# A change to a kernel

A Trainium2 kernel in raw Bass. Each change is traced through the code before it is run; then its result is given, and at the end why.

## The inputs

From the reference program:

~~~python
D_MODEL = 1024
BATCH = 1
SEQ = 512
DEPTH = 1
CHUNK = 64
N_PREV_CHUNKS = 8
BAND_CHUNKS = N_PREV_CHUNKS + 1
N_HEADS = 16
HEAD_DIM = 64
D_ATTN = N_HEADS * HEAD_DIM
D_CONV = D_MODEL
CONV_WIDTH = 3
MAX_REL = 256
D_FF = 4 * D_MODEL
N_BRANCHES = 2
EPS = 1e-6
NEG_INF = -1e30
DEPTH_2 = 2
F32 = jnp.float32
N_MIXERS = 4
GRID_W = 64
MEM_LEN = 256
NORM_EPS = 1e-6
ATT_HEADS = 16
ATT_KV_HEADS = 4
ATT_HEAD_DIM = D_MODEL // ATT_HEADS
ATT_Q_W = ATT_HEADS * ATT_HEAD_DIM
ATT_KV_W = ATT_KV_HEADS * ATT_HEAD_DIM
ROPE_THETA = 10000.0
WINDOW = 128
ATT_BLOCK = 128
NA_ROWS_MAX = 8
NA_COLS = 16
NA_QCOLS = 16
NA_KCOLS = NA_QCOLS + NA_COLS
X_HEADS = 4
X_HEAD_DIM = 128
X_W = X_HEADS * X_HEAD_DIM
HG_KEY_DIM = 128
HG_HEADS = D_MODEL // HG_KEY_DIM
HG_VAL_DIM = D_MODEL // HG_HEADS
HG_W = HG_HEADS * HG_KEY_DIM
HG_CHUNK = 16
SSM_INNER = 2 * D_MODEL
SSM_HEAD_DIM = 64
SSM_HEADS = SSM_INNER // SSM_HEAD_DIM
SSM_GROUPS = 8
SSM_HEADS_PER_GROUP = SSM_HEADS // SSM_GROUPS
def setup_inputs(seed=0):
    out = dict(first_inputs(seed))
    for name, value in second_inputs(seed + 1).items():
        if name != "x":
            out[name + "_2"] = value
    return out
def setup_inputs(seed=0):
    import zlib
    import numpy as np
    out = dict(_drawn_inputs(seed))
    spreads = {}
    factors = {'q_norm_g': 8.0,
     'k_norm_g': 8.0,
     'conv_b': 4.901,
     'b_gate': 8.0,
     'mem_norm_g_2': 4.602,
     'a_sink_2': 8.0,
     'b_lb_logits_2': 60.632,
     'ffn_conv_b_2': 4.283,
     'b_norm_g_2': 8.0}
    for name, (base, spread) in spreads.items():
        noise = np.random.default_rng([zlib.crc32(name.encode()), seed]).standard_normal(out[name].shape)
        drawn = base * np.exp(spread * noise) if base else spread * noise
        out[name] = jnp.asarray(drawn.astype(out[name].dtype))
    for name, factor in factors.items():
        out[name] = (out[name] * factor).astype(out[name].dtype)
    return out
~~~

## The kernel

This version passes the check below. Parts that the changes do not touch are left out, as marked.

~~~python
from contextlib import ExitStack, contextmanager
import numpy as np
import concourse.bass as bass
from concourse import mybir
F32 = mybir.dt.float32
F32R = mybir.dt.float32r
ALU = mybir.AluOpType
ACT = mybir.ActivationFunctionType
P = 128
T = 512
D = 1024
DT = D // P
# ... lines 13 to 18 stand in the diff
HEADS, HEAD_DIM, CHUNK, MAX_REL = 16, 64, 64, 256
FF1 = 4 * D
HALF = FF1 // P // 2
AHEAD = 3
P_BUFS = AHEAD + 2
EXT_W = 640
MEM = 256
KV_HEADS = 4
X_HEADS = 4
FF2 = 2816 // P
HG_HEADS, HG_CHUNK = 8, 16
CHUNKS = T // HG_CHUNK
# ... lines 31 to 40 left out
for _name, _n in [
    ("norm1_g", 8), ("norm2_g", 8), ("q_g", 1), ("k_g", 1), ("conv_w", 24), ("conv_b", 8), ("b_gate", 16),
# ... lines 43 to 61 left out
MASK_W = _at
class Stage:
    def __init__(self, name, cbs, kt, first_slot, first_cb, prev):
# ... lines 65 to 68 left out
        self.free = None
    def made(self, c):
        if self.lead and isinstance(c, int) and c < BANKS:
            return self.first_slot + BANKS * self.kt // SLOT_TILES
        if self.kt % SLOT_TILES == 0:
            return c * (self.kt // SLOT_TILES) + self.first_slot + self.kt // SLOT_TILES
        return self.first_slot + ((c + 1) * self.kt - 1) // SLOT_TILES + 1
    def bank(self, c):
        return (self.first_cb + c) % BANKS
# ... lines 78 to 85 left out
    def __call__(self, ins, sem=None):
        sem = self.own if sem is None else sem
# ... lines 88 to 99 left out
        before = dict(self.count)
# ... lines 101 to 119 left out
class Joined:
    def __init__(self, first, tiles, second):
        self.first, self.tiles, self.second = first, tiles, second
    def __getitem__(self, index):
        _, k, cols = index
        return self.first[:, k, cols] if k < self.tiles else self.second[:, k - self.tiles, cols]
# ... lines 126 to 130 left out
def build(nc, stream, x_in, mem_in, consts_in, rope_in, params_in, masks_in, ext_in, out):
# ... lines 132 to 141 left out
    with ExitStack() as ctx:
        def sem(name):
            return ctx.enter_context(nc.semaphore(name))
        KB = 1024
# ... lines 146 to 151 left out
        x_res = sb("x_res", [DT, T], 48 * KB)
        h_hi = sb("h_hi", [DT, T], 64 * KB, F32R)
        h_lo = sb("h_lo", [DT, T], 80 * KB, F32R)
# ... lines 155 to 199 left out
        mem_k = [ar(f"mem_k{i}", [X_HEADS, MEM], 80 + 8 * i) for i in range(2)]
        mem_v = [ar(f"mem_v{i}", [MEM // P, X_HEADS * P], 84 + 8 * i) for i in range(2)]
# ... lines 202 to 204 left out
        o_hi3 = Joined(ar("o_hi_x", [X_HEADS, T], 24, F32R), X_HEADS, sb("o_hi_heads", [HG_HEADS, T], 80 * KB, F32R))
# ... lines 206 to 208 left out
        xq = ar("xq", [X_HEADS, T], 48)
        probs2 = ar("probs2", [P_BUFS, T], 56)
        probs2_t = ar("probs2_t", [2, T], 66)
        y_all = sb("y_all", [DT, T], 64 * KB)
# ... lines 213 to 215 left out
        masks_f32 = ar("masks_f32", [MASK_W], 0)
        hg_in = [ar(f"hg_in{i}", [5, T], 24 + 10 * i) for i in range(2)]
        hg_v = ar("hg_v", [BLOCKS, P], 44)
        (hg_key_f, hg_key_b, hg_qd_f, hg_qd_b, hg_grow_f, hg_grow_b, hg_qb_f, hg_qb_b) = [
            ar(n, [T], 46 + 2 * i) for i, n in enumerate(
                ["hg_key_f", "hg_key_b", "hg_qd_f", "hg_qd_b", "hg_grow_f", "hg_grow_b", "hg_qb_f", "hg_qb_b"])]
        hg_s_f, hg_s_b, hg_ke_f, hg_ke_b = [ar(n, [BLOCKS, P], 62 + 2 * i) for i, n in enumerate(
# ... lines 223 to 233 left out
            return consts[:, c:c + n]
        def param(name, i=0):
            c = PARAM_COLS[name]
            if isinstance(i, int):
                return params[:, c + i:c + i + 1]
            return params[:, bass.ds(i + c, 1)]
        acc = [ctx.enter_context(nc.psum_tensor(f"acc{i}", [P, T], F32)) for i in range(BANKS)]
        ps_s = [ctx.enter_context(nc.psum_tensor(f"ps_s{i}", [P, T], F32)) for i in range(2)]
# ... lines 242 to 249 stand in the diff
        bias_in = [sem(f"bias_in{i}") for i in range(2)]
        hi_made = sem("hi_made")
        split_made = sem("split_made")
        slot_done = sem("slot_done")
        for s in stages.values():
            s.free = sem(f"free_{s.name}")
        dve_own = sem("dve_own")
        setup_done = sem("setup_done")
# ... lines 258 to 267 left out
        y_sq = sem("y_sq")
        y_sq_used = sem("y_sq_used")
# ... lines 270 to 311 left out
        for h in range(HEADS):
# ... lines 313 to 321 left out
            for t in range(BLOCKS):
                lo, hi = max(0, t - 1), min(BLOCKS, t + 2)
                m = CONST_COLS["win_mask"] + (lo - t + 1) * P
                units_win.append(Unit(
                    q=q_win[off:off + HEAD_DIM, h // 2, t * P:(t + 1) * P], k=k_win[off:off + HEAD_DIM, kv // 2, lo * P:hi * P],
                    width=(hi - lo) * P, bias=consts[:, m:m + (hi - lo) * P], scale=1.0, sink=(param("sink", h), small["neg_sink"][:, h:h + 1]),
# ... lines 328 to 330 left out
        for layer in range(2):
            for h in range(X_HEADS):
# ... lines 333 to 338 left out
        CONV_TILES = stages["conv"].cbs * DT // len(units1)
        conv_turn = lambda c: ((c + 1) * DT - 1) // CONV_TILES + 1
        XQ_FIRST, XQ_TILES = 13, 3
        xq_turn = lambda c: ((c - XQ_FIRST + 1) * DT - 1) // XQ_TILES + 1
        MEM_INPUT = xq_turn(stages["a_in"].cbs - 1)
        MEM_SUMS = MEM_INPUT + DT // 2 + 1
        MEM_LEAD = [MEM_INPUT + 1 + k for k in range(4)] + [MEM_SUMS, MEM_SUMS, MEM_SUMS + 1, MEM_SUMS + 2]
        MEM_FIRST, MEM_TILES = MEM_LEAD[-1] + 2, 3
        mem_turn = lambda c: MEM_FIRST + ((c - BANKS + 1) * DT - 1) // MEM_TILES + 1
# ... lines 348 to 367 stand in the diff
                    sp.dma_start(w_raw[:, s, :], stream[bass.ds(it * RING + s, 1)].rearrange("a p n -> p (a n)"))\
                        .then_inc(loaded[s], 16)
            for i in range(0, DT, 2):
                sp.wait_ge(x_ready, 3 * DT + i + 2)
                sp.dma_start(out[:, i:i + 2, :], x_res[:, i:i + 2, :]).then_inc(stored, 16)
            sp.wait_ge(stored, 16 * DT // 2)
        @block.gpsimd
        def _(pool):
            def split(it, s):
                pool.wait_ge(loaded[s], it * 16 + 16)
                if not isinstance(it, int):
                    pool.wait_ge(slot_done, it * RING + (s + 1 - RING))
# ... lines 380 to 392 left out
        def lagged(cbs, first, upto):
            plan, nxt = {}, 0
            for c in range(first, cbs + 1):
# ... lines 396 to 400 left out
        def _(pe):
            n = {"sq": 0, "y": 0, "rms": 0, "v": 0, "rope": 0, "unit": 0, "o": 0, "h": 0}
# ... lines 403 to 407 left out
            def three_passes(st, ps, s, t, x_hi, x_lo, k, cols):
# ... lines 409 to 412 left out
                if t == SLOT_TILES - 1:
                    mm.then_inc(slot_done, 1)
            def bank_free(st, c):
                if isinstance(c, int) and c < BANKS:
                    if st.prev is not None:
                        pe.wait_ge(st.prev.free, st.prev.cbs - BANKS + c + 1)
                else:
                    pe.wait_ge(st.free, c - (BANKS - 1))
            def products(st, it, body, j, x_hi, x_lo, cols=T, ready=None):
                bank_free(st, it * body + j)
                for k in range(st.kt):
# ... lines 424 to 428 left out
                    three_passes(st, acc[st.bank(j)][:, 0:cols], (st.first_slot + tile // SLOT_TILES) % RING,
                                 tile % SLOT_TILES, x_hi, x_lo, k, cols)
            def lead_step(st, k, x_hi, x_lo, cols=T):
                for c in range(BANKS):
# ... lines 433 to 437 left out
                    three_passes(st, acc[st.bank(c)][:, 0:cols], (st.first_slot + tile // SLOT_TILES) % RING,
# ... lines 439 to 445 left out
            def block_tiles(st, first, end, x_hi, x_lo, cols=T):
                for tile in range(first, end):
                    c, k = divmod(tile, st.kt)
                    if k == 0:
                        bank_free(st, c)
                    if tile % SLOT_TILES == 0:
                        pe.wait_ge(split_made, st.first_slot + tile // SLOT_TILES + 1)
                    three_passes(st, acc[st.bank(c)][:, 0:cols], (st.first_slot + tile // SLOT_TILES) % RING,
                                 tile % SLOT_TILES, x_hi, x_lo, k, cols)
            def block_at(st, c, x_hi, x_lo):
                block_tiles(st, c * st.kt, (c + 1) * st.kt, x_hi, x_lo)
# ... lines 457 to 466 left out
            def waits_for(sem_, first):
                return lambda k: pe.wait_ge(sem_, first + k + 1)
            def sum_square(i, tiles, ones, cols=T, sq=square):
# ... lines 470 to 472 left out
                pe.wait_ge(sq_ready, n["sq"] + 1)
                nc.tensor.matmul(ps_t[:, 0:cols], ones, sq[:, n["sq"] % sq.shape[1], 0:cols],
                                 start=(i == 0), stop=(i == tiles - 1)).then_inc(sq_used, 1)
                n["sq"] += 1
# ... lines 477 to 479 left out
            def transpose_v(st, c, src, blocks=BLOCKS):
                n["v"] += 1
                take_t(v_ready, n["v"])
                pe.wait_ge(st.free, c + 1)
                for b in range(blocks):
                    mm = nc.tensor.transpose(ps_t[:, b * P:(b + 1) * P], src[:, b * P:(b + 1) * P], const("ident"))
                mm.then_inc(vt_done, 1)
            def rotate(st, i):
                take_t(rope_done, i + 1)
                pe.wait_ge(st.free, i + 1)
                src = q_win[:, i, :] if i < DT else k_win[:, i - DT, :]
                nc.tensor.matmul(ps_t[:], const("rot"), src, start=True, stop=True).then_inc(rope_rot, 1)
            def attention(units, p, p_t, also):
# ... lines 493 to 500 left out
                def turn(i):
# ... lines 502 to 504 left out
                    src = p[:, (u0 + i) % P_BUFS, :]
                    for b in range(u.width // P):
                        mm = nc.tensor.transpose(ps_t[:, b * P:(b + 1) * P], src[:, b * P:(b + 1) * P], const("ident"))
# ... lines 508 to 523 left out
                for i in range(len(units)):
                    scores(i + AHEAD + 1)
                    turn(i)
                    if i:
                        weigh(i - 1)
                    for work in also.get(i, []):
                        work()
                weigh(len(units) - 1)
                n["unit"] += len(units)
# ... lines 533 to 539 stand in the diff
            plan = lagged(st.cbs, BANKS, 2 * DT)
            for c in range(BANKS, st.cbs):
                block_at(st, c, h_hi, h_lo)
                for i in plan[c]:
                    sum_square(0, 1, const("pair_ones"))
                if c > 2 * DT:
                    transpose_v(st, c - 1, v_feat[:, (c - 1) % 2, :])
            transpose_v(st, st.cbs - 1, v_feat[:, (st.cbs - 1) % 2, :])
            pe.wait_ge(v_ready, n["v"])
            pe.wait_ge(qk_ready, 2 * DT)
            conv_st = stages["conv"]
            attention(units1, probs, probs_t, {
                i: [lambda i=i: block_tiles(conv_st, CONV_TILES * i, CONV_TILES * (i + 1), h_hi, h_lo)] for i in range(len(units1))})
            looped(stages["gate"], 4, h_hi, h_lo)
            st = stages["proj"]
            def proj(it):
                first = isinstance(it, int)
                for j in range(4):
                    if j % 2 == 0:
                        products(st, it, 4, j, o_hi1, o_lo1, ready=waits_for(o_ready, 0) if first and j == 0 else None)
                    else:
                        products(st, it, 4, j, y_hi, y_lo, ready=waits_for(y_ready, 0) if first and j == 1 else None)
# ... lines 562 to 564 left out
            looped(stages["out"], 4, h_hi, h_lo, ready=waits_for(m_ready, 0))
            for half in range(2):
                looped(stages[f"up{half}"], 4, h_hi, h_lo, ready=waits_for(h_ready, n["h"]),
                       then=input_norm if half == 0 else None)
                looped(stages[f"down{half}"], 4, u_hi, u_lo, ready=waits_for(u_ready, half * HALF))
# ... lines 570 to 583 left out
            def conv_mlp(layer):
                looped(stages[f"ffn_in{layer}"], 4, h_hi, h_lo, ready=waits_for(h_ready, n["h"]), then=input_norm)
                n["h"] += DT
                st = stages[f"ffn_out{layer}"]
                for c in range(st.cbs):
                    if c == 0:
                        products(st, 0, st.cbs, 0, hid_hi, hid_lo, ready=waits_for(hid_ready, layer * FF2))
                    else:
                        block_at(st, c, hid_hi, hid_lo)
                post_norm()
            def mixer_out(st, x_hi):
                for c in range(BANKS, st.cbs):
                    block_at(st, c, x_hi, o_lo2)
                post_norm()
            st = stages["a_in"]
            lead(st, h_hi, h_lo, waits_for(h_ready, n["h"]), input_norm)
            n["h"] += DT
            plan = lagged(XQ_FIRST, BANKS, 10)
            for c in range(BANKS, XQ_FIRST):
                block_at(st, c, h_hi, h_lo)
# ... lines 604 to 612 left out
            def mem_lead(k):
                pe.wait_ge(h_ready, 3 * DT + k + 1)
                lead_step(mem_st, k, h_hi, h_lo, MEM)
            also = {i: [] for i in range(len(units_win) + len(units_x[0]))}
            first_xq, end_xq = XQ_FIRST * DT, st.cbs * DT
            for i, a in enumerate(range(first_xq, end_xq, XQ_TILES)):
                also[i].append(lambda a=a: block_tiles(st, a, min(a + XQ_TILES, end_xq), h_hi, h_lo))
# ... lines 620 to 625 left out
            for i in range((mem_st.cbs - BANKS) * DT // MEM_TILES):
                first = BANKS * DT + MEM_TILES * i
                also[MEM_FIRST + i].append(lambda first=first: block_tiles(mem_st, first, first + MEM_TILES, h_hi, h_lo, MEM))
            def mem_ready():
                pe.wait_ge(stages["a_in"].free, stages["a_in"].cbs)
                pe.wait_ge(mem_st.free, mem_st.cbs)
# ... lines 632 to 636 left out
            for k, turn_ in enumerate(A_OUT_TURNS):
                also[X_FIRST + turn_].append(lambda k=k: out_lead(k))
            n["h"] += DT
            attention(units_win + units_x[0], probs2, probs2_t, also)
            st = out_st
            for k in range(len(A_OUT_TURNS), st.kt):
                out_lead(k)
            mixer_out(st, o_hi2)
            conv_mlp(0)
# ... lines 646 to 655 stand in the diff
            def out_lead(k):
# ... lines 657 to 665 stand in the diff
                def own(d, bank, at):
                    for b in range(BLOCKS):
                        mm = nc.tensor.matmul(bank[:, at + b * P:at + (b + 1) * P], key[d][:, b * P:(b + 1) * P],
                                              qd[d][:, b * P:(b + 1) * P], start=True, stop=True)
                    return mm
                def level(d, i, bank, at):
                    half = HG_CHUNK << i
                    for b in range(BLOCKS):
                        cols = slice(b * P, (b + 1) * P)
                        if i == 0:
                            k_ = rest[:, d, cols]
                            q_ = qd[d][:, cols].rearrange("p (s x t) -> p s x t", x=2, t=half)[:, :, 1 - d, :]
                        else:
                            k_, q_ = hg_level_k[d][:, i - 1, cols], hg_level_q[d][:, i - 1, b * P // 2:(b + 1) * P // 2]
                        mm = nc.tensor.matmul(bank[:, at + b * P // 2:at + (b + 1) * P // 2], k_, q_, start=True, stop=True)
                    return mm
                if part == 0:
# ... lines 683 to 689 left out
                else:
                    pe.wait_ge(hg_s, 3 * h + part)
                    if part == 1:
# ... lines 693 to 704 left out
            def head_updates(h, d):
                bank = ps_s[1 - d]
# ... lines 707 to 709 left out
                for b in range(BLOCKS - 1):
                    src = b + d
                    mm = nc.tensor.matmul(bank[:, b * P:(b + 1) * P], [hg_ke_f, hg_ke_b][d][:, src, :], hg_v[:, src, :],
                                          start=True, stop=True)
                mm.then_inc(hg_u, 1)
            def head_out(h):
                pe.wait_ge(hg_chain, h + 1)
                pe.wait_ge(o_taken, n["o"])
                for b in range(BLOCKS):
                    cols = slice(b * P, (b + 1) * P)
# ... lines 720 to 724 left out
                    for i, (left, right) in enumerate(parts):
# ... lines 726 to 729 left out
            for h in range(HG_HEADS):
                head_in(h + 1, 0)
                if h:
                    head_updates(h - 1, 1)
                head_in(h + 1, 1)
                if h:
                    head_out(h - 1)
                transpose_v(st, X_HEADS + 5 * h + 1, hg_in[h % 2][:, 1, :])
                head_in(h + 1, 2)
                if h:
                    sum_square(0, 1, const("ones"), sq=ffn_tmp[:, 0:1, :])
                else:
                    head_in(1, 3)
                    head_in(1, 4)
                head_scores(h, 0)
                head_keys(h, 0)
                if h:
                    head_in(h + 1, 3)
                head_scores(h, 1)
                head_keys(h, 1)
                if h:
                    head_in(h + 1, 4)
                head_scores(h, 2)
                head_updates(h, 0)
            head_updates(HG_HEADS - 1, 1)
            out_lead(10)
            head_out(HG_HEADS - 1)
            sum_square(0, 1, const("ones"), sq=ffn_tmp[:, 0:1, :])
# ... lines 758 to 761 left out
        def _(act):
            n = {"sq": 0, "y": 0, "rms": 0, "unit": 0}
            def squared(src, cols=T, sq=square):
                bufs = sq.shape[1]
                if n["sq"] >= bufs:
                    act.wait_ge(sq_used, n["sq"] - bufs + 1)
                nc.scalar.activation(sq[:, n["sq"] % bufs, 0:cols], src, ACT.Square).then_inc(sq_ready, 1)
                n["sq"] += 1
            def post_norm(st, sq=square):
                for i in range(DT):
                    if i < 2:
# ... lines 773 to 780 stand in the diff
                act.wait_ge(summed, sums)
                if n["rms"]:
                    act.wait_ge(rms_used, n["rms"])
                nc.scalar.activation(dst[:, 0:cols], ps_t[:, 0:cols], ACT.Sqrt, scale=scale, bias=eps).then_inc(rms_ready, 1)
                n["rms"] += 1
            def norm(src, sem_, first, cols=T, sq=square):
                for i in range(DT):
                    act.wait_ge(sem_, first + i + 1)
                    squared(src[:, i, 0:cols], cols, sq)
                root(n["sq"], 1.0 / D, small["eps_d"][:], cols)
            def attention(units, p, p_t, also):
# ... lines 792 to 805 left out
                def take(i):
                    u, b = units[i], (u0 + i) % 2
                    act.wait_ge(pt_made, u0 + i + 1)
                    if u0 + i >= 2:
                        act.wait_ge(pv_done, u0 + i - 1)
                    nc.scalar.activation(p_t[:, b, 0:u.width], ps_t[:, 0:u.width], ACT.Copy).then_inc(pt_ready, 1)
# ... lines 812 to 819 left out
                    load_bias(0)
                    load_bias(BLOCKS)
                for i in range(AHEAD):
                    exps(i)
                for i in range(len(units)):
                    take(i)
                    exps(i + AHEAD)
                    if i in also:
                        also[i]()
# ... lines 829 to 835 stand in the diff
            for c in range(2 * DT + 1):
                if c < 2 * DT:
                    act.wait_ge(st.free, c + 1)
                    squared(qk[:, c, :])
                if c:
                    root(DT + c, 1.0, small["eps_q"][:])
            act.wait_ge(setup_done, 2)
            nc.scalar.activation(small["lb_exp"][:], small["lb_exp"][:], ACT.Exp).then_inc(setup_act, 1)
            attention(units1, probs, probs_t, {})
            for c in range(2 * DT):
                act.wait_ge(stages["gate"].free, c + 1)
                nc.scalar.activation(gates[:, c, :], gates[:, c, :], ACT.Tanh, scale=0.5,
                                     bias=small["half_gate_b"][:, c:c + 1]).then_inc(gate_ready, 1)
            norm(x_res, stages["out"].free, 0)
# ... lines 850 to 857 left out
            norm(x_res, stages["down1"].free, 0)
            def mem_squares(tiles):
                for i in tiles:
# ... lines 861 to 863 left out
            also[MEM_SUMS] = lambda: root(n["sq"], 1.0 / D, small["eps_d"][:], MEM)
            attention(units_win + units_x[0], probs2, probs2_t, also)
            post_norm(stages["a_out"])
            norm(x_res, x_ready, 0)
            gelus(0)
            post_norm(stages["ffn_out0"], sq=ffn_tmp)
            norm(x_res, x_ready, DT)
# ... lines 871 to 873 left out
            def head_act(h, j, func, done):
                if 0 <= h < HG_HEADS:
                    act.wait_ge(st.free, X_HEADS + 5 * h + j + 1)
                    t_ = hg_in[h % 2][:, j, :]
                    nc.scalar.activation(t_, t_, func).then_inc(done, 1)
            def head_in(h):
                for j in (2, 3):
                    head_act(h, j, ACT.Sigmoid, hg_sig)
                head_act(h, 0, ACT.Silu, hg_silu_q)
                head_act(h - 1, 4, ACT.Silu, hg_silu_g)
            def head_square(h):
                act.wait_ge(hg_o, h + 1)
                squared(ps_o[:], sq=ffn_tmp[:, 0:1, :])
            def head_root():
                root(n["sq"], 1.0 / P, small["eps_v"][:], dst=ffn_tmp[:, 1, :])
# ... lines 889 to 893 left out
            head_in(0)
            for h in range(HG_HEADS):
# ... lines 896 to 899 left out
                for d, (qd, grow) in enumerate([(hg_qd_f, hg_grow_f), (hg_qd_b, hg_grow_b)]):
# ... lines 901 to 904 left out
                for d, way in enumerate("fb"):
# ... lines 906 to 917 left out
                head_in(h + 1)
                head_keys(h, 1)
            head_square(HG_HEADS - 1)
            head_root()
            post_norm(stages["b_out"])
            norm(x_res, x_ready, 2 * DT)
            gelus(1)
            post_norm(stages["ffn_out1"], sq=ffn_tmp)
        @block.vector
        def _(dve):
            step = Order(dve, dve_own)
            n = {"y": 0, "rms": 0, "v": 0, "unit": 0, "sink": 0, "vbuf": 0}
            def split(src, hi, lo, sem_, gain=None):
                step.wait()
                if gain is None:
                    step(nc.vector.tensor_copy(hi, src))
                    step.wait()
                    step(nc.vector.tensor_tensor(lo, src, f32(hi), ALU.subtract), sem_)
                else:
                    step(nc.vector.tensor_scalar(hi, src, gain, None, ALU.mult))
                    step.wait()
                    step(nc.vector.scalar_tensor_tensor(lo, src, gain, f32(hi), ALU.mult, ALU.subtract), sem_)
            def invert_rms(dst, src=rms, cols=T):
# ... lines 941 to 943 left out
                step(nc.vector.reciprocal(dst[:, 0:cols], src[:, 0:cols]), rms_used)
            def layer_input(src, gain, cols=T, tiles=range(DT)):
                for i in tiles:
                    split(src[:, i, 0:cols], h_hi[:, i, 0:cols], h_lo[:, i, 0:cols], h_ready, gain(i))
            def add_norm(gain, next_gain=None):
# ... lines 949 to 956 left out
                for i in range(DT):
                    step.wait()
                    t_ = normed[:, i % 2, :]
                    step(nc.vector.scalar_tensor_tensor(t_, y_all[:, i, :], gain(i), ps_o[:], ALU.mult, ALU.mult),
                         o_taken if i == DT - 1 else None)
                    step.wait()
                    step(nc.vector.tensor_tensor(x_res[:, i, :], x_res[:, i, :], t_, ALU.add), x_ready)
                    if next_gain is not None:
                        split(x_res[:, i, :], h_hi[:, i, :], h_lo[:, i, :], h_ready, next_gain(i))
            def take(st, c, dst):
                dve.wait_ge(slot_done, st.made(c))
                step.wait()
# ... lines 969 to 975 stand in the diff
                        step.wait()
                        if i == 1:
# ... lines 978 to 983 stand in the diff
                step.wait()
                src, by = acc[st.bank(c)][:, 0:cols], rstd_in[:, 0:cols]
                if factor is None:
                    step(nc.vector.tensor_tensor(dst, src, by, ALU.mult), st.free)
                else:
                    step(nc.vector.scalar_tensor_tensor(dst, src, factor, by, ALU.mult, ALU.mult), st.free)
            def feat_v(st, c, buf, cols=T):
                if n["v"] >= 1:
# ... lines 992 to 1036 left out
                for i in range(len(units)):
                    scale(i)
                    for work in also.get(i, []):
                        work()
                    if i:
                        out_of(i - 1)
                out_of(len(units) - 1)
                n["unit"] += len(units)
            for dst, value in [("eps_d", EPS), ("eps_q", HEAD_DIM * EPS), ("eps_v", EPS)]:
# ... lines 1046 to 1055 stand in the diff
            step(nc.vector.tensor_scalar(small["k_g8"][:], param("k_g"), float(HEAD_DIM) ** 0.5, None, ALU.mult))
            step.wait()
            c = PARAM_COLS["sink"]
            step(nc.vector.tensor_scalar(small["neg_sink"][:], params[:, c:c + HEADS], -1.0, None, ALU.mult))
            step.wait()
            c = PARAM_COLS["b_gate"]
            step(nc.vector.tensor_scalar(small["half_gate_b"][:], params[:, c:c + 16], 0.5, None, ALU.mult))
            lb = lambda d, l: params[:, PARAM_COLS["lb_logits"] + 16 * d + 8 * l:PARAM_COLS["lb_logits"] + 16 * d + 8 * l + 8]
            ex = lambda d, l: small["lb_exp"][:, 16 * d + 8 * l:16 * d + 8 * l + 8]
# ... lines 1065 to 1074 left out
            for c in range(st.cbs):
# ... lines 1076 to 1079 left out
                for i in plan.get(c, []):
                    invert_rms(rstd)
                    step.wait()
                    step(nc.vector.scalar_tensor_tensor(qk[:, i, :], qk[:, i, :], param("q_g") if i < DT else
# ... lines 1084 to 1098 left out
            def conv(c):
                i, part = divmod(c, 3)
                t_, u = ffn_tmp[:, 0, :], ffn_tmp[:, 1, :]
                scaled(conv_st, c, t_ if part == 0 else u)
                step.wait()
                if part == 1:
                    w = [param("conv_w", 8 * k + i) for k in range(3)]
                    step(nc.vector.tensor_tensor(u, u, t_, ALU.mult))
                    step.wait()
                    step(nc.vector.tensor_scalar(t_, u, w[2], param("conv_b", i), ALU.mult, ALU.add))
# ... lines 1109 to 1112 left out
                elif part == 2:
# ... lines 1114 to 1128 left out
            for i in range(DT):
                for b in range(2):
                    g = gates[:, DT * b + i, :]
                    dve.wait_ge(slot_done, st.made(2 * i + b))
                    step.wait()
                    step(nc.vector.scalar_tensor_tensor(g, g, 1.0, acc[st.bank(2 * i + b)][:], ALU.add, ALU.mult), st.free)
                step.wait()
                step(nc.vector.tensor_tensor(gates[:, i, :], gates[:, i, :], gates[:, DT + i, :], ALU.add))
                split(gates[:, i, :], h_hi[:, i, :], h_lo[:, i, :], m_ready)
            st = stages["out"]
            for i in range(DT):
                dve.wait_ge(slot_done, st.made(i))
                step.wait()
                step(nc.vector.scalar_tensor_tensor(x_res[:, i, :], acc[st.bank(i)][:], 0.5, x_res[:, i, :], ALU.mult, ALU.add),
                     st.free)
            layer_input(x_res, lambda i: param("norm2_g", i))
            invert_rms(rstd_in)
            for half in range(2):
                st = stages[f"up{half}"]
                for i in range(HALF):
                    t_ = u_tmp[:, i % 2, :]
                    dve.wait_ge(slot_done, st.made(i))
                    step.wait()
                    step(nc.vector.scalar_tensor_tensor(t_, acc[st.bank(i)][:], 0.0, rstd_in[:], ALU.max, ALU.mult), st.free)
# ... lines 1153 to 1155 left out
                st = stages[f"down{half}"]
                for i in range(DT):
                    dve.wait_ge(slot_done, st.made(i))
                    step.wait()
                    step(nc.vector.tensor_tensor(x_res[:, i, :], acc[st.bank(i)][:], x_res[:, i, :], ALU.add), st.free)
            def conv_mlp(layer, next_gain):
                invert_rms(rstd_in)
                st = stages[f"ffn_in{layer}"]
                def conv(i):
                    g, t_ = hid_tmp[:, i, :], ffn_tmp[:, i % 2, :]
                    w = [param("ffn_w", (3 * layer + k) * FF2 + i) for k in range(3)]
                    scaled(st, 2 * i, g)
                    step.wait()
                    step(nc.vector.tensor_scalar(t_, g, w[1], param("ffn_b", layer * FF2 + i), ALU.mult, ALU.add))
# ... lines 1170 to 1185 left out
                add_norm(lambda i: param("norm_g", 32 * layer + 24 + i), next_gain)
            def mixer_out(layer):
                take_y(stages["ab"[layer] + "_out"], square)
                add_norm(lambda i: param("norm_g", 32 * layer + 8 + i), lambda i: param("norm_g", 32 * layer + 16 + i))
            def split_out(i, o_hi):
                split(o2[:, i, :], o_hi[:, i, 0:T], o_lo2[:, i, :], o_ready)
            layer_input(x_res, lambda i: param("norm_g", i))
# ... lines 1193 to 1231 left out
            for i in range(DT):
                also[MEM_INPUT + i // 2].append(lambda i=i: layer_input(mem, lambda i: param("mem_g", i), MEM, [i]))
# ... lines 1234 to 1240 left out
            for j in range(X_HEADS - 1):
                also[X_FIRST + BLOCKS * (j + 1) + 1].append(lambda j=j: split_out(DT + j, o_hi2))
            attention(units_win + units_x[0], probs2, also)
            split_out(DT + X_HEADS - 1, o_hi2)
            mixer_out(0)
            conv_mlp(0, lambda i: param("norm_g", 32 + i))
            invert_rms(rstd_in)
            st = stages["b_in"]
            for j in range(X_HEADS):
                scaled(st, j, xq[:, j, :])
            def head_in(h, j):
# ... lines 1252 to 1258 stand in the diff
                step.wait()
                step(nc.vector.memset(s_[:], 0.0))
            by_chunk = lambda ap: ap.rearrange("p (c t) -> p c t", t=HG_CHUNK)
            key, qd, grow, qb = (hg_key_f, hg_key_b), (hg_qd_f, hg_qd_b), (hg_grow_f, hg_grow_b), (hg_qb_f, hg_qb_b)
            small_of = lambda name, d: small[name + "_" + "fb"[d]]
            for t_ in [*hg_level_k, end_f, end_b]:
                step.wait()
                step(nc.vector.memset(t_[:], 0.0))
            def near_of(d, side, level):
                return (near_f, near_b)[d][:, (3 * side + level) * CHUNKS:(3 * side + level + 1) * CHUNKS]
            def head_decays(h):
# ... lines 1270 to 1278 left out
                for d in range(2):
                    b_ = hg_in[h % 2][:, 2 + d, :]
                    way = slice(None) if d == 0 else slice(None, None, -1)
# ... lines 1282 to 1285 left out
                for d in range(2):
# ... lines 1287 to 1291 left out
                    for side in range(2):
                        back = d != side
                        way = slice(None, None, -1) if back else slice(None)
# ... lines 1295 to 1311 left out
            def head_levels(h):
                def decayed(dst, src, d, side, level, half, done=None):
                    by = near_of(d, side, level)
                    if half is None:
                        src, dst, by = by_chunk(src), by_chunk(dst), by.unsqueeze(2).to_broadcast([P, CHUNKS, HG_CHUNK])
                    else:
                        m = 2 << level
                        pick = lambda ap: ap.rearrange("p (s x c t) -> p s x c t", x=2, c=m, t=HG_CHUNK)[:, :, half]
                        src = pick(src)
                        dst = pick(dst) if side else dst.rearrange("p (s c t) -> p s c t", c=m, t=HG_CHUNK)
                        by = by.rearrange("p (s x c) -> p s x c", x=2, c=m)[:, :, half].unsqueeze(3).to_broadcast(
                            [P, CHUNKS // m // 2, m, HG_CHUNK])
                    step.wait()
                    step(nc.vector.tensor_tensor(dst, src, by, ALU.mult), done)
# ... lines 1326 to 1336 left out
                for d in range(2):
                    decayed(qb[d][:], qd[d][:], d, 0, 2, None)
                    before, decay, blk = near_of(d, 0, 2), small_of("decay", d), small_of("block", d)
                    at_ = slice(0 if d else BLOCK_CHUNKS - 1, None, BLOCK_CHUNKS)
                    step.wait()
                    step(nc.vector.tensor_tensor(blk[:], before[:, at_], decay[:, at_], ALU.mult))
            def head_scores(h, part):
                dve.wait_ge(hg_st, 3 * h + part + 1)
                into = [hg_s_f, hg_s_b]
                def keep(d, level, bank, at, done=None):
                    m = MASK_COLS["fb"[d] + str(level)]
                    mask = masks[:, m:m + (P if level == 0 else P // 2)]
                    if level == 0:
                        dst = into[d][:]
                        dims = [P, BLOCKS, P]
                        src = bank[:, at:at + T].rearrange("p (b n) -> p b n", n=P)
                        mask = mask.unsqueeze(1).to_broadcast(dims)
                    else:
                        half = HG_CHUNK << (level - 1)
                        spans = P // half // 2
                        dst = into[d][:].rearrange("p b (s x t) -> p b s x t", x=2, t=half)[:, :, :, 1 - d, :]
                        src = bank[:, at:at + T // 2].rearrange("p (b s t) -> p b s t", b=BLOCKS, t=half)
                        mask = mask.rearrange("p (s t) -> p s t", t=half).unsqueeze(1).to_broadcast(
                            [P, BLOCKS, spans, half])
                    step.wait()
                    step(nc.vector.copy_predicated(dst, mask, src), done)
                if part == 0:
# ... lines 1364 to 1366 left out
                elif part == 1:
# ... lines 1368 to 1373 left out
            def head_states(h):
                for d, state in enumerate([hg_state_f, hg_state_b]):
# ... lines 1376 to 1386 left out
                            step(nc.vector.scalar_tensor_tensor(state[:, b, :], state[:, b + 2 * d - 1, :], blk[:, over:over + 1],
                                                                u_[:, b, :], ALU.mult, ALU.add), done)
            def head_out(h):
                invert_rms(rstd_head, ffn_tmp[:, 1, :])
                step.wait()
                step(nc.vector.scalar_tensor_tensor(o2[:, X_HEADS + h, :], ps_o[:], param("b_norm_g", h), rstd_head[:], ALU.mult, ALU.mult),
                     o_taken)
                dve.wait_ge(hg_silu_g, h + 1)
                step.wait()
# ... lines 1396 to 1404 stand in the diff
                head_in(h + 1, 2)
                if h:
                    head_out(h - 1)
                head_scores(h, 0)
# ... lines 1409 to 1415 stand in the diff
            head_states(HG_HEADS - 1)
            head_out(HG_HEADS - 1)
            split_out(X_HEADS + HG_HEADS - 1, o_hi3)
            mixer_out(1)
            conv_mlp(1, None)
def weight_tiles(w):
    k, n = w.shape
    return w.reshape(k // P, P, n // P, P).transpose(2, 0, 1, 3).reshape(-1, P, P)
def columns(a):
    return np.ascontiguousarray(a.reshape(-1, P).T)
def span_mask(i, half, d):
    queries = i[i // half % 2 == (1 if d == "f" else 0)]
    keys_in = i // half % 2 == (0 if d == "f" else 1)
    return keys_in[:, None] & (i[:, None] // half // 2 == queries[None, :] // half // 2)
def shape_constants():
# ... lines 1431 to 1433 left out
    half = HEAD_DIM // 2
    for m in range(P):
        if m % HEAD_DIM < half:
            rot[m + half, m] = -1.0
        else:
            rot[m - half, m] = 1.0
# ... lines 1440 to 1450 left out
    inv = np.float32(10000.0) ** (-np.arange(half, dtype=np.float32) / np.float32(half))
    angle = (np.arange(T, dtype=np.float32)[None, :] * inv[i % half][:, None]).astype(np.float64)
    rope = np.stack([np.cos(angle), np.sin(angle)], 1).astype(np.float32)
    return consts, rope, masks
def layout(a):
# ... lines 1456 to 1460 left out
    conv = [win[24 + 8 * part + i] for i in range(DT) for part in (1, 2, 0)]
# ... lines 1462 to 1468 left out
    b_in = [b_in[40 + i] for i in range(X_HEADS)] + [b_in[8 * part + h] for h in range(HG_HEADS) for part in range(5)]
# ... lines 1470 to 1476 left out
    tiles = np.concatenate([np.asarray(o).reshape(-1, P, P) for o in order])
    at = 0
    for name, cbs, kt in STAGES:
        if name in LEAD:
            lead = tiles[at:at + BANKS * kt]
            tiles[at:at + BANKS * kt] = lead.reshape(BANKS, kt, P, P).transpose(1, 0, 2, 3).reshape(-1, P, P).copy()
        at += cbs * kt
    stream = np.ascontiguousarray(tiles.reshape(-1, SLOT_TILES, P, P).transpose(0, 2, 1, 3)).reshape(-1, P, SLOT_TILES * P)
    pair = lambda g: np.concatenate([g, g])
    params = np.concatenate([
        columns(a["norm1_g"]), columns(a["norm2_g"]), columns(pair(a["q_norm_g"])), columns(pair(a["k_norm_g"])),
# ... lines 1488 to 1493 left out
    return {"stream": stream, "x_in": by_tile(a["x"]), "mem_in": by_tile(a["mem_2"]), "consts_in": consts, "rope_in": rope,
            "params_in": np.ascontiguousarray(params), "masks_in": masks, "ext_in": np.stack([ext[:, P - 1 - q:P - 1 - q + T] for q in range(P)], 1)}
# ... lines 1496 to 1505 left out
~~~

## The check

Each version is built for the chip and then run in the instruction-level simulator with its race detector on. The run must end, and the outputs must be finite and agree with the reference within bounds. A version can fail by a data race, a semaphore race, a deadlock, NaN or inf, wrong values, a read of memory that it has not written, or a refusal by the build. The simulator fills memory that was never written with NaN and refuses most reads of bytes that still belong to an earlier tile.

## Change 1, to the kernel above

~~~diff
--- before.py
+++ after.py
@@ -13,6 +13,7 @@
 BLOCKS = T // P
 EPS = 1e-6
 NEG = -1e30
+X_PARTS = 4
 RING = 4
 SLOT_TILES = 8
 BANKS = 4
@@ -242,8 +243,9 @@
         ps_t = ctx.enter_context(nc.psum_tensor("ps_t", [P, T], F32))
         ps_o = ctx.enter_context(nc.psum_tensor("ps_o", [P, T], F32))
         params_loaded = sem("params_loaded")
-        x_loaded = [sem(f"x_loaded{i}") for i in range(2)]
+        x_loaded = [sem(f"x_loaded{i}") for i in range(X_PARTS)]
         small_in = sem("small_in")
+        masks_loaded = sem("masks_loaded")
         rope_loaded = sem("rope_loaded")
         mem_loaded = sem("mem_loaded")
         loaded = [sem(f"loaded{i}") for i in range(RING)]
@@ -348,20 +350,21 @@
         A_OUT_TURNS = [2, 3, 4, 5, 6, 7, 8, 9, 10, 12, 15]
         X_FIRST = len(units_win)
         B_IN_TILES = 3
-        b_in_turn = lambda j: ((j + 1) * DT - 1) // B_IN_TILES + 1
+        HEAD_TILES = [0, 8, 16, 26, 36, 40]
+        b_in_turn = lambda j: ((j + 1) * DT - 1) // B_IN_TILES
         block = ctx.enter_context(nc.Block())
         @block.sync
         def _(sp):
             sp.dma_start(w_raw[:, 0, :], stream[0]).then_inc(loaded[0], 16)
             sp.dma_start(params[:], params_in).then_inc(params_loaded, 16)
-            for i in range(2):
-                half = slice(i * DT // 2, (i + 1) * DT // 2)
-                sp.dma_start(x_res[:, half, :], x_in[:, half, :]).then_inc(x_loaded[i], 16)
+            for i in range(X_PARTS):
+                part = slice(i * DT // X_PARTS, (i + 1) * DT // X_PARTS)
+                sp.dma_start(x_res[:, part, :], x_in[:, part, :]).then_inc(x_loaded[i], 16)
             sp.dma_start(w_raw[:, 1, :], stream[1]).then_inc(loaded[1], 16)
             sp.dma_start(consts[:], consts_in).then_inc(small_in, 16)
             for s in range(2, RING):
                 sp.dma_start(w_raw[:, s, :], stream[s]).then_inc(loaded[s], 16)
-            sp.dma_start(masks_f32[:], masks_in).then_inc(small_in, 16)
+            sp.dma_start(masks_f32[:], masks_in).then_inc(masks_loaded, 16)
             with sp.Fori(1, n_slots // RING, 1) as it:
                 for s in range(RING):
                     sp.wait_ge(split_made, it * RING + (s + 1 - RING))
@@ -533,7 +536,7 @@
             st = stages["qkv"]
             def first_norm(k):
                 if k == 0:
-                    pe.wait_ge(small_in, 32)
+                    pe.wait_ge(small_in, 16)
                 input_norm(k)
             lead(st, h_hi, h_lo, waits_for(h_ready, 0), first_norm)
             n["h"] += DT
@@ -646,10 +649,10 @@
             st = stages["b_in"]
             lead(st, h_hi, h_lo, waits_for(h_ready, n["h"]), input_norm)
             n["h"] += DT
-            pe.wait_ge(st.free, X_HEADS)
             def head_in(h, j):
                 if h < HG_HEADS:
-                    block_at(st, X_HEADS + 5 * h + j, h_hi, h_lo)
+                    first = (X_HEADS + 5 * h) * DT
+                    block_tiles(st, first + HEAD_TILES[j], first + HEAD_TILES[j + 1], h_hi, h_lo)
                 else:
                     out_lead(2 * j)
                     out_lead(2 * j + 1)
@@ -657,9 +660,11 @@
                 pe.wait_ge(o_ready, DT + 12 + k + 1)
                 lead_step(stages["b_out"], k, o_hi3, o_lo2)
             first = X_HEADS * DT
+            block_tiles(st, first, first + B_IN_TILES, h_hi, h_lo)
+            pe.wait_ge(st.free, X_HEADS)
             attention(units_x[1], probs2, probs2_t, {
                 i: [lambda a=a: block_tiles(st, first + a, first + min(a + B_IN_TILES, 5 * DT), h_hi, h_lo)]
-                for i, a in enumerate(range(0, 5 * DT, B_IN_TILES))})
+                for i, a in enumerate(range(B_IN_TILES, 5 * DT, B_IN_TILES))})
             def head_scores(h, part):
                 pe.wait_ge(hg_k, h + 1)
                 qd, key, rest = (hg_qd_f, hg_qd_b), (hg_grow_f, hg_grow_b), hg_in[h % 2][:, 2:4, :]
@@ -773,8 +778,13 @@
                         act.wait_ge(sq_used, n["sq"])
                     else:
                         act.wait_ge(y_sq_used, DT * n["y"] + i - 1)
-                    act.wait_ge(st.free, i + 1)
-                    nc.scalar.activation(sq[:, i % 2, :], y_all[:, i, :], ACT.Square).then_inc(y_sq, 1)
+                    if i < DT - 1:
+                        act.wait_ge(st.free, i + 1)
+                        src = y_all[:, i, :]
+                    else:
+                        act.wait_ge(slot_done, st.made(i))
+                        src = acc[st.bank(i)][:]
+                    nc.scalar.activation(sq[:, i % 2, :], src, ACT.Square).then_inc(y_sq, 1)
                 n["y"] += 1
                 root(n["y"], 1.0 / D, small["eps_d"][:], BLOCKS, summed=y_sum)
             def root(sums, scale, eps, cols=T, dst=rms, summed=sq_used):
@@ -829,7 +839,7 @@
                 n["unit"] += len(units)
             act.wait_ge(setup_done, 1)
             for i in range(DT):
-                act.wait_ge(x_loaded[2 * i // DT], 16)
+                act.wait_ge(x_loaded[X_PARTS * i // DT], 16)
                 squared(x_res[:, i, :])
             root(DT, 1.0 / D, small["eps_d"][:])
             st = stages["qkv"]
@@ -969,7 +979,7 @@
                 step(nc.vector.tensor_copy(dst, acc[st.bank(c)][:]), st.free)
             def take_y(st, sq):
                 for i in range(DT + 1):
-                    if i < DT:
+                    if i < DT - 1:
                         take(st, i, y_all[:, i, :])
                     if i:
                         dve.wait_ge(y_sq, DT * n["y"] + i)
@@ -978,6 +988,7 @@
                             step(nc.vector.tensor_copy(rstd_in[:], sq[:, 0, :]), y_sq_used)
                         else:
                             step(nc.vector.tensor_tensor(rstd_in[:], rstd_in[:], sq[:, (i - 1) % 2, :], ALU.add), y_sq_used)
+                take(st, DT - 1, y_all[:, DT - 1, :])
             def scaled(st, c, dst, factor=None):
                 cols = dst.shape[-1]
                 dve.wait_ge(slot_done, st.made(c))
@@ -1046,10 +1057,10 @@
                 step.wait()
                 step(nc.vector.memset(small[dst][:], value), setup_done if dst == "eps_v" else None)
             dve.wait_ge(params_loaded, 16)
-            for i in range(2):
+            for i in range(X_PARTS):
                 dve.wait_ge(x_loaded[i], 16)
-                layer_input(x_res, lambda i: param("norm1_g", i), tiles=range(i * DT // 2, (i + 1) * DT // 2))
-            dve.wait_ge(small_in, 32)
+                layer_input(x_res, lambda i: param("norm1_g", i), tiles=range(i * DT // X_PARTS, (i + 1) * DT // X_PARTS))
+            dve.wait_ge(masks_loaded, 16)
             step.wait()
             step(nc.vector.tensor_copy(masks[:], masks_f32[:]))
             step.wait()
@@ -1252,7 +1263,7 @@
                 if h < HG_HEADS:
                     scaled(st, X_HEADS + 5 * h + j, hg_in[h % 2][:, j, :])
                 else:
-                    for i in [range(2, 4), range(4, 7), range(7, 9), range(9, 11), ()][j]:
+                    for i in [range(4, 6), range(6, 8), range(8, 10), range(10, 11), ()][j]:
                         split_out(i, o_hi3)
             attention(units_x[1], probs2, {b_in_turn(j): [lambda j=j: head_in(0, j)] for j in range(5)})
             for s_ in (hg_s_f, hg_s_b):
@@ -1396,9 +1407,12 @@
                 step(nc.vector.tensor_tensor(o2[:, X_HEADS + h, :], o2[:, X_HEADS + h, :], hg_in[h % 2][:, 4, :], ALU.mult))
             for h in range(HG_HEADS):
                 head_decays(h)
-                head_in(h + 1, 0)
+                if h < HG_HEADS - 1:
+                    head_in(h + 1, 0)
                 if h:
                     head_states(h - 1)
+                if h == HG_HEADS - 1:
+                    head_in(h + 1, 0)
                 head_queries(h)
                 head_in(h + 1, 1)
                 head_levels(h)
@@ -1409,7 +1423,7 @@
                 head_in(h + 1, 3)
                 head_scores(h, 1)
                 if h == HG_HEADS - 2:
-                    for i in range(2):
+                    for i in range(X_HEADS):
                         split_out(i, o_hi3)
                 head_in(h + 1, 4)
                 head_scores(h, 2)
~~~

### Trace

1. Hunks in the diff's order.
- `X_PARTS = 4`; `x_loaded` grows from 2 to 4 semaphores; `masks_loaded` is new.
- `HEAD_TILES` is new; `b_in_turn` loses its `+ 1`.
- SP loads `x_in` in quarters and counts the mask load on `masks_loaded`.
- PE `first_norm` waits `small_in` 16.
- PE `head_in` runs uneven tile ranges of `b_in`; three tiles move before the attention and its `st.free` wait.
- ACT `post_norm` squares tile 7 straight from an `acc` bank; DVE `take_y` copies tile 7 last.
- ACT and DVE follow the quartered `x_loaded`; DVE waits `masks_loaded`.
- DVE `split_out` calls move earlier, touching `o_hi3`, `o_lo2` and `o_ready`; the last `head_in(8, 0)` goes behind `head_states(6)`.

2. Input quarters. Part i covers tiles 2i and 2i+1. ACT uses `x_loaded[X_PARTS * i // DT]`: i=0 gives 0, i=3 gives 1, i=7 gives 3. DVE uses `range(i * DT // X_PARTS, (i + 1) * DT // X_PARTS)`, the same pairs. Each semaphore has one DMA and a wait for 16, the full completion count that the Trainium skill's DMA page asks for. Three more semaphores in total is small growth; the total is not printed.

3. Is `small_in` 16 now ambiguous? Only the `consts` DMA increments it, so 16 means consts landed. With the masks still on it, 16 could have been a mix of two DMAs; the separate semaphore prevents that. DVE no longer waits for consts directly. Its printed setup statements read `params` and `masks_f32`. Window masks are read as `bias` much later, after PE results that follow PE's wait. Lines 1065 to 1074 and any other waits on `small_in` are left out.

4. Does anything overwrite `masks_f32` at arena 0 before the copy? DVE waits `masks_loaded` 16 before its copy, and the `step.wait()` calls behind the copy put its own later writes after it. PE writes no SBUF. ACT's attention comes behind `setup_done` 2, whose increment is in left-out lines. No printed writer is freed early.

5. PE tiles before attention. `first` is 32, so tiles 32..34 are block 4. At k=0 `bank_free(st, 4)` waits free 1, met by DVE's `scaled(st, 0, ...)`, which needs only the lead. Then free 4 is awaited, so `xq` is complete before any score. The loop starts at a=3: i=0 runs 3..5, i=1 runs 6..8, i=12 runs only 39, because `min(42, 40)` is 40. No tile is lost or repeated.

6. Does DVE wait on a block that PE has not reached? `b_in_turn` gives 2, 5, 7, 10, 13. Block 0's tile 7 is in PE turn 1, block 1's tile 15 in turn 4, block 4's tile 39 in turn 12. Each DVE work is one turn behind PE, the old distance. PE's block 8 starts with tile 32, in turn 9, and needs free 5, released at DVE turn 2. No cycle appears. The local name `first` inside `head_in` does not disturb the outer one that the lambdas read.

7. Uneven head ranges. j=0: 0..7; j=1: 8..15; j=2: 16..25; j=3: 26..35; j=4: 36..39. Together 40 tiles. A slot holds 8 tiles and each head starts on a slot boundary, so `tile % SLOT_TILES == 0` still waits at every new slot, and `slot_done` rises at t=7.

8. Could a block begun early deadlock? Block (h+1,3) begins in j=2 and needs all of head h's blocks freed; DVE takes (h,4) in iteration h-1, before `head_scores(h - 1, 2)`. Block (h+1,4) begins in j=3 and needs (h+1,0) freed. For h=0 PE reaches it before `head_scores(0, 0)`, but DVE's `head_in(1, 0)` follows only `head_decays(0)`, fed by ACT from head 0. For h=6, (7,0) is still taken in its old place, since only h=7 is moved. The partial sum stays in a bank not given away until `free` allows, and interleaved matmuls use `ps_s`, `ps_t` and `ps_o`.

9. Tile 7 of `post_norm`. ACT waits `slot_done` for `st.made(7)`. For kt=22 that is first_slot + 175//8 + 1 = first_slot + 22, the last slot; tile 175 has t=7, so the count arrives. Does DVE read the same bank meanwhile? The PSUM page makes ACT and DVE reads of one bank and quadrant a collision. DVE in loop trip i=8 waits `y_sq` for `DT * n["y"] + 8`, ACT's eighth square, and only then runs `take(st, DT - 1, ...)`. While ACT reads bank 7, DVE can read only tile 6's bank or `sq`.

10. Next writer of that bank: next stage c=3 waits prev.free 8, incremented by the late take, which follows ACT's completion. ACT's wait for `y_sq_used` 6 before reusing `sq[:, 1, :]` is served by DVE trips 1..6, none needing tile 7. `add_norm` reads `y_all[:, 7, :]` after the take, with `step.wait()`. PE's own `post_norm` waits are left out; the sum it consumes is complete at trip 8.

11. Early `split_out`. `o_hi_x` lies at arena 24, tiles 2 KB each, and `hg_in0` also begins at 24. So tiles 2 and 3 overwrite `hg_in0[:, 2:4]`, head 6's `rest`. PE reads `rest` in `level(d, 0, ...)`. Was that done? DVE's `head_scores(6, 1)` waits `hg_st` 20, so PE parts 0 and 1 are complete. Which part holds level 0 is in left-out lines 683 to 689 and 693 to 704. Level 0 in part 1 would be covered; this is not proved by a printed line. `head_out(6)` reads `hg_in0[:, 4, :]`, at 32, outside tiles 0..3.

12. Head tiles of `o_hi3` alias `h_lo` at 80 KB. Tiles 4 and 5 are written in iteration 7, after DVE took block (7,4) in iteration 6, whose `slot_done` covers PE's last `h_lo` read. The sources: 4..9 are heads 0..5, finished by iteration 6; tile 10 is head 6, split at j=3 behind `head_out(6)`. The order 0..3, 4..10, 11 is sequential, so `o_ready` counts match `out_lead(k)`. The placement of `o_lo2` is left out.

13. Deadlock in iteration 7: `out_lead(0..3)` use splits from iteration 6. `out_lead(4)` is after PE's `head_out(6)`, which needs `head_states(6)`; DVE runs that, then split 4 and 5. Splits 6..9 precede `head_scores(7, 0)`, and 10 follows it, before PE's `out_lead(10)`. Nothing loops.

14. Weighing. No fault follows from the printed lines. The riskiest new access is the overwrite of `hg_in0` tiles 2 and 3, closed by `dve.wait_ge(hg_st, 3 * h + part + 1)` if level 0 is in part 1; next is ACT's read of `acc`, closed by the `y_sq` wait. The forecast is a pass, with the remaining risk a race at step 11 or an unseen alias.

Verdict before the run: it passes the check (chance of passing: 80 in 100).

### Result

The version passed the check.

## Why change 1 passed

A near version failed with a data race:

~~~text
PsumBankConflict: PSUM bank conflict (core 0): DVE READ(acc3) and the earlier Activation READ(acc3) both use PSUM bank 3, partitions 0-31, and nothing orders them: the earlier instruction is Activation instruction #463 and engine DVE is only synchronized with Activation instructions through #461.
Prior Instruction I-11659 : ACT Activation wait:S[slot_done]>=196 out=[dt.float32@square_79_set+512:[[1024, 128], [1, 512]]] in=[dt.float32@acc3_set:[[512, 128], [1, 512]], 0, 1, 0] func=ActivationFunctionType.Square  update:S[y_sq]++1
[cut]
~~~

From that version to this one (the hunks that bear on the fault; 10 others are left out):

~~~diff
--- before.py
+++ after.py
@@ -977,5 +980,5 @@
             def take_y(st, sq):
                 for i in range(DT + 1):
-                    if i < DT:
+                    if i < DT - 1:
                         take(st, i, y_all[:, i, :])
                     if i:
@@ -986,4 +989,5 @@
                         else:
                             step(nc.vector.tensor_tensor(rstd_in[:], rstd_in[:], sq[:, (i - 1) % 2, :], ALU.add), y_sq_used)
+                take(st, DT - 1, y_all[:, DT - 1, :])
             def scaled(st, c, dst, factor=None):
                 cols = dst.shape[-1]
~~~

The easiest place to break is the last tile of `post_norm`. ACT now squares it from PSUM (`src = acc[st.bank(i)][:]`) under `slot_done` alone, and DVE must copy the same bank into `y_all`. The skill's PSUM page says ScalarE and VectorE reads of one bank and quadrant collide, so both sides need an order although neither writes.

The passing version takes tile 7 out of the loop with `if i < DT - 1:` and puts `take(st, DT - 1, y_all[:, DT - 1, :])` after it. By then trip i=8 has passed `dve.wait_ge(y_sq, DT * n["y"] + i)`, which is ACT's eighth square, so the two reads are ordered. The copy's `st.free` then also follows ACT's read, which keeps the next stage's PE writer off the bank.

The near version has `if i < DT:`. Its trip 7 copies tile 7 after only the wait of trip 6, the sixth square (tile 5). The message says exactly this: ACT #463 reads `acc3` with `square` at +512 (odd tile), and DVE is synchronized only through #461, two squares earlier. The slot waits allow both reads once `slot_done` reaches 196. The ten other hunks are not printed; the note above the diff sets them apart from those that bear on the fault.

On a chip. No chip run of this version is shown, and a pass in the simulator leaves that open.

The trace in hindsight. The forecast was right. Step 9 decided it, by the `y_sq` wait of trip 8 before the late take; step 10 rightly adds the next writer. Step 9 has one false sentence: "While ACT reads bank 7, DVE can read only tile 6's bank". `BANKS` is 4 and the message names `acc3`. Tile 6's copy is already over, since ACT's preceding square waits `st.free` for it. The conclusion stands.

Step 14 ranks the `hg_in0` overwrite above this read; the near run shows the `acc` read was the place that breaks. Step 11 guessed that level 0 is in part 1, and steps 3, 4, 10 and 12 leaned on left-out lines. The pass shows the checker found no race there, but not which part holds level 0.

To carry over. When a second engine starts reading a PSUM bank directly, check that one reader's access to that bank waits for the other reader's completion, even if both only read, and that the bank's release follows both.
